# A change to a kernel

A Trainium2 kernel in raw Bass. Each change is traced through the code before it is run; then its result is given, and at the end why.

## The inputs

From the reference program:

~~~python
D_MODEL = 1024
BATCH = 1
SEQ = 512
DEPTH = 1
EPS = 1e-6
GLA_HEADS = 4
GLA_DK = 64
GLA_DV = 128
GLA_GATE_RANK = 16
GLA_TAU = 16.0
GLA_CHUNK = 64
DSA_HEADS = 8
DSA_Q_RANK = 256
DSA_KV_RANK = 128
DSA_HEAD_DIM = 64
DSA_V_DIM = 64
IDX_HEADS = 8
IDX_DIM = 32
DSA_TOPK_MAX = 256
Q_BLOCK = 128
MLSTM_HEADS = 4
MLSTM_DQK = 64
MLSTM_DV = 128
MLSTM_CONV = 4
MLSTM_CHUNK = 64
N_EXPERTS = 64
TOP_K = 6
N_GROUPS = 8
TOPK_GROUPS = 4
EXPERT_FF = 256
SHARED_FF = 256
ROUTED_SCALE = 2.5
TOKEN_BLOCK = 128
GLA_QK = GLA_HEADS * GLA_DK
GLA_V = GLA_HEADS * GLA_DV
DSA_V = DSA_HEADS * DSA_V_DIM
MLSTM_QK = MLSTM_HEADS * MLSTM_DQK
MLSTM_V = MLSTM_HEADS * MLSTM_DV
IN_SIZES = (GLA_QK, GLA_QK, GLA_V, GLA_V, GLA_GATE_RANK,
            DSA_Q_RANK, DSA_KV_RANK, IDX_DIM, IDX_HEADS,
            MLSTM_QK, MLSTM_QK, MLSTM_V, MLSTM_HEADS, MLSTM_HEADS, MLSTM_V,
            3 * D_MODEL)
N_IN = sum(IN_SIZES)
kernel_name = 'hybrid_gla_dsa_mlstm_moe'
~~~

The reference program's inputs, by name, type and shape:

~~~text
x: float32 [1, 512, 1024]
c: float32 [1, 1024]
ada_w: float32 [1, 1024, 6144]
ada_b: float32 [1, 6144]
norm_mix: float32 [1, 1024]
norm_ffn: float32 [1, 1024]
w_in: float32 [1, 1024, 6592]
gla_w_a2: float32 [1, 16, 256]
gla_b_a: float32 [1, 256]
gla_norm: float32 [1, 512]
dsa_norm_q: float32 [1, 256]
dsa_norm_kv: float32 [1, 128]
dsa_w_uq: float32 [1, 256, 8, 64]
dsa_w_uk: float32 [1, 128, 8, 64]
dsa_w_uv: float32 [1, 128, 8, 64]
dsa_w_qi: float32 [1, 256, 8, 32]
mlstm_conv: float32 [1, 4, 512]
mlstm_b_i: float32 [1, 4]
mlstm_b_f: float32 [1, 4]
mlstm_norm: float32 [1, 512]
w_up_a: float32 [1, 512, 1024]
w_up_b: float32 [1, 512, 1024]
w_up_c: float32 [1, 512, 1024]
w_o: float32 [1, 1024, 1024]
router_w: float32 [1, 1024, 64]
router_bias: float32 [1, 64]
exp_w_gate: float32 [1, 64, 1024, 256]
exp_w_up: float32 [1, 64, 1024, 256]
exp_w_down: float32 [1, 64, 256, 1024]
sh_w_gate: float32 [1, 1024, 256]
sh_w_up: float32 [1, 1024, 256]
sh_w_down: float32 [1, 256, 1024]
norm_final: float32 [1024]
~~~

## The kernel

This version passes the check below. Parts that the changes do not touch are left out, as marked.

~~~python
from contextlib import ExitStack
import numpy as np
import concourse.bass as bass
from concourse import mybir
F32 = mybir.dt.float32
F32R = mybir.dt.float32r
I32 = mybir.dt.int32
U32 = mybir.dt.uint32
ALU = mybir.AluOpType
ACT = mybir.ActivationFunctionType
AX = mybir.AxisListType.X
P = 128
BANKS = 8
EPS = 1e-6
NEG_MASK = -1e30
NEG_FUTURE = -1e38
NEG_TAKEN = -3e38
IN_SIZES = dict(qa=256, ka=256, va=512, ga=512, a_lr=16, cq=256, ckv=128, k_idx=32, w_idx=8,
                qc=256, kc=256, vc=512, ic=4, fc=4, oc=512, gates=3072)
COL = {}
_at = 0
for _n, _w in IN_SIZES.items():
    COL[_n] = _at
    _at += _w
def tile_cols(i, n=P):
    return slice(i * n, (i + 1) * n)
def merge_steps():
    return [(m, b) for m in range(0, 8, 2) for b in range(3)]
def wo_order():
    return [(i, q) for q in range(2) for i in range(4)] + [(i, q) for i in range(4) for q in (2, 3)]
def product_order():
# ... lines 32 to 83 left out
    out += [("sg0", "sg_ready", 1), ("su0", "actS_ready", 1)]
    out += [("tot", "tot_read", 1), ("sg1", "sg_ready", 2), ("ue", "ue_ready", 1), ("uc", "uc_ready", 1)]
    out += [(f"pos{i}", "slot_done", i + 1) for i in range(4)]
    out += [("lists", "lists_ready", 1), ("su1", "actS_ready", 2)]
    out += [(f"sd{i}{n}", "sd_read", 2 * i + n + 1) for i in range(4) for n in range(2)]
    return out
def hybrid_kernel(nc, a, out):
    T, D = a["x"].shape[1:]
    TT, KT = T // P, D // P
    E = a["router_w"].shape[2]
    FF = a["exp_w_gate"].shape[3]
    TOPK, GROUPS, TOPG = 6, 8, 4
    KEYS = T // 4
    UNITS = E + T * TOPK // P
# ... lines 98 to 102 left out
    with ctx:
        sems = {}
        def sem(name):
            if name not in sems:
                sems[name] = ctx.enter_context(nc.semaphore(name))
            return sems[name]
        def sb(name, shape, dt=F32):
            return ctx.enter_context(nc.sbuf_tensor(name, shape, dt))
        def sb_two(name, shape):
            with nc.sbuf_tensor(name, shape, F32) as plain:
                pass
            parts = sb(name + "_parts", shape, F32R)
            return plain, parts
        bank = [ctx.enter_context(nc.psum_tensor(f"bank{i}", [P, 512], F32)) for i in range(BANKS)]
# ... lines 117 to 120 left out
        RING = 3
        ring, ringp = sb_two("ring", [P, 2 * RING, 2048])
        arena, arenap = sb_two("arena", [P, 22528])
        ident = sb("ident", [P, P])
        ones = sb("ones", [P, P])
        causal = sb("causal", [P, P])
        before = sb("before", [P, P])
        future = sb("future", [P, P], I32)
        negc = sb("negc", [P, P])
        small = sb("small", [P, T])
# ... lines 131 to 143 left out
            def __init__(self, tensor, start=0, end=None):
                self.t, self.at, self.end = tensor, start, end
            def take(self, *shape, dt=F32, parts=P):
                n = int(np.prod(shape))
                assert self.end is None or self.at + n <= self.end, (self.at, n, self.end)
                v = self.t[0:parts, self.at:self.at + n]
                if dt not in (F32, F32R):
                    v = v.bitcast(dt)
                self.at += n
                if len(shape) == 2:
                    v = v.rearrange("p (a b) -> p a b", a=shape[0])
                elif len(shape) == 3:
                    v = v.rearrange("p (a b c) -> p a b c", a=shape[0], b=shape[1])
                elif len(shape) == 4:
                    v = v.rearrange("p (a b c d) -> p a b c d", a=shape[0], b=shape[1], c=shape[2])
                return v
        END = 22528
# ... lines 161 to 170 left out
        S = ra.take(2, TT, 2, P)
# ... lines 172 to 190 left out
        W = [rc.take(T) for _ in range(2)]
        SW = rc.take(TT, T)
# ... lines 193 to 207 left out
        rl = [rb1.take(T) for _ in range(2)]
        I_s = rb1.take(T)
        selm = craw[:, 0, :].bitcast(I32)
        wi0 = sb("wi0", [8, T])
        top8 = sb("top8", [P, 8])
        rb2 = Region(arena, rb.at, END)
        Pn, PT, olT = rb2.take(8, T), rb2.take(TT, T), rb2.take(8, T)
        L = [rb2.take(T) for _ in range(2)]
        nmax, psum = sb("nmax", [P, 8]), sb("psum", [P, 8])
        modB = arena[:, 18432:22528].rearrange("p (a b) -> p a b", a=4)
# ... lines 218 to 221 left out
        rm.at = 6144
# ... lines 223 to 236 left out
        for b in (1, 0):
            w_at[b] = rw_.at
            rw_.at += 6144
        def pieces(t, at):
            return [t[:, at + 2048 * k:at + 2048 * k + 2048] for k in range(3)]
        w_raw = [pieces(ringf, w_at[b]) for b in range(2)]
        w_lo = [pieces(ringp[:].rearrange("p s n -> p (s n)"), w_at[b]) for b in range(2)]
        w_hi = [pieces(arenap, 6144 * b) for b in range(2)]
        re.at = 12288
        nfin = re.take(D)
# ... lines 247 to 269 left out
        wk = sb("wk", [P, TT, 8])
        slotf, sloti = sb("slotf", [P, TOPK]), sb("sloti", [P, 3, TOPK], I32)
        placef = sb("placef", [P, 2, TOPK])
        row1 = sb("row1", [P, TT, TOPK])
        LISTS = UNITS + 2
        toks, rows_y, absent = (sb(n, [P, LISTS], I32) for n in ("toks", "rows_y", "absent"))
        is_row = [arena[:, at:at + TOPK * P].rearrange("p (k r) -> p k r", k=TOPK) for at in (14336, 15104)]
        is_unit = [v.rearrange("p (k u) -> p k u", k=TOPK)
                   for v in (arena[:, 13312:13312 + TOPK * LISTS], rr.take(TOPK * LISTS))]
        ucolf = sb("ucolf", [E, 1])
# ... lines 280 to 286 left out
        row_of = [sb(f"row_of{b}", [P, 1], I32) for b in range(2)]
        eall = sb("eall", [P, TT, 8])
        sgS = [oT[1][:, 2 + m, :] for m in range(2)]
        rs = Region(arena, 16384, 18432)
        actS, wtmp2 = rs.take(2, T), rs.take(T)
        yk = [arena[:, 6144 * b:6144 * b + 6144].rearrange("p (k n) -> p k n", k=TOPK) for b in range(2)]
        routed = [hT[:, 2 * b:2 * b + 2, :].rearrange("p a b -> p (a b)") for b in range(2)]
        sq_out = ring[:, 0:1, 0:D].rearrange("p a b -> p (a b)")
        h_dram = nc.dram_tensor("h_dram", [T, D], F32).ap()
        y_dram = nc.dram_tensor("y_dram", [T * TOPK, D], F32).ap()
# ... lines 297 to 299 left out
        splits = []
        def slot_view(n, off, *shape, t=ring, at=0):
            v = t[:, at + n % RING, off:off + int(np.prod(shape))]
            return v.rearrange("p (a b) -> p a b", a=shape[0])
        def load(name, parts, last, split=True):
            n = len(loads)
            loads.append((name, [(slot_view(n, off, *shape), src) for off, shape, src in parts], last))
            if split:
                splits.append(name)
        def load_cols(name, c, last, n=256):
            load(name, [(0, (8, n), w_in[:, :, c:c + n])], last)
        def load_cond(c):
            for h in range(2):
                load(f"adr{c}{h}", [(0, (4, 512), ada[:, 4 * h:4 * h + 4, 2048 + 512 * c:2560 + 512 * c])],
                     ("further_ready", 1 + 2 * c + h), split=False)
# ... lines 315 to 339 left out
        load("w_rt", [(0, (8, E), a["router_w"][0].rearrange("(p j) e -> p j e", j=8))], "rt3", split=False)
        load("w_shg", [(0, (8, 256), a["sh_w_gate"][0].rearrange("(p j) f -> p j f", j=8))], "sg1", split=False)
        load("w_shu", [(0, (8, 256), a["sh_w_up"][0].rearrange("(p j) f -> p j f", j=8))], "su1", split=False)
        load("w_shd", [(0, (2, D), a["sh_w_down"][0].rearrange("(p m) n -> p m n", m=2))], "sd31", split=False)
        load_at = {name: n for n, (name, _, _) in enumerate(loads)}
        landed = {}
        count = [0] * RING
        for n, (name, parts, _) in enumerate(loads):
            count[n % RING] += 16 * len(parts)
            landed[name] = (n % RING, count[n % RING])
        def loaded(eng, name):
            s, v = landed[name]
            eng.wait_ge(sem(f"ring_loaded{s}"), v)
        def ring_view(name, off, *shape):
            return slot_view(load_at[name], off, *shape)
        def hi_view(name, *shape):
            return slot_view(load_at[name], 0, *shape, t=ringp, at=RING)
        def lo_view(name, *shape):
            return slot_view(load_at[name], 0, *shape, t=ringp)
        def size_of(name):
            return int(np.prod(loads[load_at[name]][1][0][0].shape[1:]))
        def split_wait(eng, name, part):
            eng.wait_ge(sem(part), splits.index(name) + 1)
        def done(eng, name):
            n = number[name]
            eng.wait_ge(sem("products_done"), n + 1)
            return bank[n % BANKS]
# ... lines 367 to 376 left out
        GAPS = {"a_lr": 0, "w_idx": 32, "ic": 64, "fc": 96}
        SMALL_CLEARED, CONSTS_READY, A_CLEARED, C_CLEARED, B_CLEARED = range(1, 6)
# ... lines 379 to 382 left out
        NCONST = [0]
        @block.sync
        def _(sp):
            def const(dst, src):
                sp.dma_start(dst, src).then_inc(sem("consts_loaded"), 16)
                NCONST[0] += 16
            for name, n in (("down_used", 1), ("y_read", 2)):
                sp.sem_inc(sem(name), n)
            def rows(v, n):
                return v.rearrange("(r p) -> r p", p=P)[0:n]
# ... lines 393 to 415 left out
            def ring_load(n):
                name, parts, last = loads[n]
                if n >= RING:
                    last = loads[n - RING][2]
                    if isinstance(last, str):
                        sp.wait_ge(sem("products_done"), number[last] + 1)
                    else:
                        sp.wait_ge(sem(last[0]), last[1])
                for dst, src in parts:
                    sp.dma_start(dst, src).then_inc(sem(f"ring_loaded{n % RING}"), 16)
# ... lines 426 to 438 left out
                                 ).then_inc(sem("extra_loaded"), 16)
# ... lines 440 to 446 left out
                sp.dma_start(h_dram[P * i:P * i + P, :], h2[:, i, :]).then_inc(sem("h_stored"), 16)
            sp.wait_ge(sem("h_stored"), 16 * TT)
# ... lines 449 to 452 left out
            def load_piece(e, b, k):
                if k < 2:
                    dst = w_raw[b][k].rearrange("p (g j f) -> p g j f", g=2, j=4)
                    for g, w in enumerate(("exp_w_gate", "exp_w_up")):
                        src = a[w][0][bass.ds(e, 1)].rearrange("e (p j) f -> (e p) j f", j=8)[:, 4 * k:4 * k + 4, :]
                        sp.dma_start(dst[:, g, :, :], src).then_inc(sem(f"w_loaded{b}{k}"), 16)
                else:
                    src = a["exp_w_down"][0][bass.ds(e, 1)].rearrange("e (p m) n -> (e p) m n", m=2)
                    sp.dma_start(w_raw[b][2].rearrange("p (m n) -> p m n", m=2), src).then_inc(sem(f"w_loaded{b}2"), 16)
            def expert(u):
                return sp.value_load(uexp[0:1, bass.ds(u, 1)], min_val=0, max_val=E - 1)
# ... lines 464 to 470 left out
            with sp.Fori(0, more) as i:
                for b in range(2):
                    u = 2 * i + b
                    e = expert(u + 2)
                    for k in range(2):
                        sp.wait_ge(sem("gu_used"), 2 * u + k + 1)
                        load_piece(e, b, k)
                    e = expert(u + 1)
                    sp.wait_ge(sem("down_used"), u + 1)
                    load_piece(e, 1 - b, 2)
            e = expert(2 * more + 1)
            sp.wait_ge(sem("down_used"), 2 * more + 1)
            load_piece(e, 1, 2)
            for b in range(2):
                sp.wait_ge(sem(f"y_stored{b}"), 16 * more + 32)
            for i in range(TT):
                if i >= 2:
                    sp.wait_ge(sem("yk_used"), (TOPK - 1) * (i - 1))
                rows_ = y_dram.rearrange("(k t) n -> t k n", k=TOPK)[P * i:P * (i + 1)]
                for h in range(2):
                    k = slice(3 * h, 3 * h + 3)
                    sp.dma_start(yk[i % 2][:, k, :], rows_[:, k, :]).then_inc(sem(f"yk_loaded{i % 2}{h}"), 16)
            for i in range(TT):
                sp.wait_ge(sem("out_ready"), i + 1)
# ... lines 495 to 497 left out
        def _(pool):
            g = nc.gpsimd
            chain = [0]
            def link(ins):
                chain[0] += 1
                ins.then_inc(sem("pool_chain"), 1)
                pool.wait_ge(sem("pool_chain"), chain[0])
            g.memset(wsm, 0.0).then_inc(sem("cleared"), 1)
            g.memset(epsc[:], EPS)
# ... lines 507 to 527 left out
            def further_condition(c):
                for h in range(2):
                    loaded(pool, f"adr{c}{h}")
                    w = ring_view(f"adr{c}{h}", 0, 4, 512)
                    weights = cs[:, 4 * h:4 * h + 4].rearrange("p (j o) -> p j o", o=1).to_broadcast([P, 4, 512])
                    link(g.tensor_tensor(w, w, weights, ALU.mult))
                    link(g.tensor_tensor(w[:, 0:2, :], w[:, 0:2, :], w[:, 2:4, :], ALU.add))
                    if h == 0:
                        ins = g.tensor_tensor(cond[c], w[:, 0, :], w[:, 1, :], ALU.add)
                    else:
                        link(g.tensor_tensor(w[:, 0, :], w[:, 0, :], w[:, 1, :], ALU.add))
                        ins = g.tensor_tensor(cond[c], cond[c], w[:, 0, :], ALU.add)
                    ins.then_inc(sem("further_ready"), 1)
                    pool.wait_ge(sem("further_ready"), 2 * c + h + 1)
            pool.wait_ge(sem("hT_ready"), 8)
            pool.wait_ge(sem("small_ready"), 1)
            for t in (qE[0], qE[1], kE[0], kE[1], qcz[0], qcz[1], S):
                ins = g.memset(t, 0.0)
            ins.then_inc(sem("cleared"), 1)
            pool.wait_ge(sem("cs_ready"), 1)
            for c in range(3):
                further_condition(c)
            pool.wait_ge(sem("oTA_ready"), 4)
            pool.wait_ge(sem("mb_ready"), 3)
            g.memset(raw, 0.0)
            g.memset(ones4, 1.0)
# ... lines 554 to 556 left out
            for c in range(3, 6):
                further_condition(c)
            pool.wait_ge(sem("oTC_ready"), 4)
            g.iota(distv, pattern=[[1, 896]], base=-384, channel_multiplier=-1,
                   allow_small_or_imprecise_dtypes=True)
            g.memset(Dm, NEG_MASK).then_inc(sem("cleared"), 1)
            for c in range(6, 8):
                further_condition(c)
            pool.wait_ge(sem("x2_ready"), 4)
            pool.wait_ge(sem("lists_ready"), 1)
            for b in range(2):
                g.memset(row_of[b][:, :], T * TOPK)
                ins = g.memset(xg[b], 0.0)
            link(ins)
            pool.wait_ge(sem("h_stored"), 16 * TT)
            pool.wait_ge(sem("table_ready"), 1)
            more = pool.value_load(npair[0:1, 0:1], min_val=1, max_val=UNITS // 2 - 1)
            def gather(b):
                pool.sem_inc(sem("gathers_begun"), 1)
                g.indirect_dma_start(out=xg[b], out_offset=None, in_=h_dram[:, :],
                                     in_offset=bass.IndirectOffsetOnAxis(ap=tok_of[b][:, 0:1], axis=0),
                                     bounds_check=T - 1, oob_is_err=False).then_inc(sem(f"xg_loaded{b}"), 16)
            for b in range(2):
                g.indirect_dma_start(out=y_dram[:, :], out_offset=bass.IndirectOffsetOnAxis(ap=row_of[b][:, 0:1], axis=0),
                                     in_=xg[b], in_offset=None, bounds_check=T * TOPK - 1, oob_is_err=False
                                     ).then_inc(sem(f"y_stored{b}"), 16)
            def copy_list(dst, lists, u, n):
                g.tensor_copy(dst[:, :], lists[:, bass.ds(u, 1)]).then_inc(sem("list_copied"), 1)
                pool.wait_ge(sem("list_copied"), n)
            for b in range(2):
                copy_list(tok_of[b], toks, b, b + 1)
                gather(b)
            def scatter(b, u, stored, n):
                pool.wait_ge(sem(f"y_stored{b}"), stored)
                copy_list(row_of[b], rows_y, u, n)
                pool.wait_ge(sem("y_read"), 2 * u + 4)
                pool.sem_inc(sem("gathers_begun"), 1)
                g.indirect_dma_start(out=y_dram[:, :], out_offset=bass.IndirectOffsetOnAxis(ap=row_of[b][:, 0:1], axis=0),
                                     in_=ys[b], in_offset=None, bounds_check=T * TOPK - 1, oob_is_err=False
                                     ).then_inc(sem(f"y_stored{b}"), 16)
            pool.wait_ge(sem("turned"), 2)
            copy_list(tok_of[0], toks, 2, 3)
            gather(0)
            with pool.Fori(0, more) as i:
                for b in range(2):
                    u = 2 * i + b
                    pool.wait_ge(sem("turned"), 2 * u + 4)
                    copy_list(tok_of[1 - b], toks, u + 3, 4 * i + 2 * b + 4)
                    gather(1 - b)
                    scatter(b, u, 16 * i + 16, 4 * i + 2 * b + 5)
            for b in range(2):
                scatter(b, 2 * more + b, 16 * more + 16, 4 * more + 4 + b)
            pool.wait_ge(sem("xg_loaded0"), 16 * more + 32)
        @block.tensor
        def _(pe):
            mm = nc.tensor.matmul
            nxt = [0]
            def begin(name):
                n = nxt[0]
                assert products[n][0] == name, (products[n][0], name)
                nxt[0] += 1
                if n >= BANKS:
                    _, s, v = products[n - BANKS]
                    pe.wait_ge(sem(s), v)
                return bank[n % BANKS]
            def end(ins):
                ins.then_inc(sem("products_done"), 1)
# ... lines 624 to 627 left out
            def column_sums(name, c, sums):
                b = begin(name)
                pe.wait_ge(sem("cond_ready" if c < 4 else "further_ready"), 2 * (c % 4 if c < 4 else c - 4) + 2)
                for m in range(4):
                    ins = mm(b[:, m:m + 1], sums[:, tile_cols(m)], ones[:, 0:1], start=True, stop=True)
                end(ins)
# ... lines 634 to 654 left out
            def project(name, piece, m, hi=None, lo=None):
                b = begin(name)
                if piece:
                    n = size_of(piece) // 8
                    hi, lo = hi_view(piece, 8, n), lo_view(piece, 8, n)
                def tokens(j):
                    if name == "small":
                        pe.wait_ge(sem("hT_lo_ready"), j + 1)
                    return hT_hi[:, j, :], hT_lo[:, j, :]
                triple(b[:, :], 8, lambda j: (hi[:, j, tile_cols(m)], lo[:, j, tile_cols(m)]), tokens, name=piece)
            def project_rows(name, piece, i):
                b = begin(name)
                hi, lo = hi_view(piece, 8, 256), lo_view(piece, 8, 256)
                triple(b[:, 0:256], 8, lambda j: (hi[:, j, :], lo[:, j, :]),
                       lambda j: (hT_hi[:, j, tile_cols(i)], hT_lo[:, j, tile_cols(i)]), False, piece)
# ... lines 670 to 745 left out
            def mean_square(h):
                pe.wait_ge(sem("squares_ready"), h + 5)
                b = begin(f"msC{h}")
                end(mm(b[:, :], ones[:, :], sqC, start=True, stop=True))
# ... lines 750 to 790 left out
            pe.wait_ge(sem("extra_loaded"), 64)
# ... lines 792 to 857 left out
            for n, (m, br) in enumerate(merge_steps()):
# ... lines 859 to 866 left out
                if n < 8:
                    b = begin(f"mr{n}")
                    pe.wait_ge(sem("diag_ready"), n + 1)
                    end(mm(b[:, :], ones[:, :], cond_merge[n % 2], start=True, stop=True))
            pe.wait_ge(sem("mT_lo_ready"), 8)
# ... lines 872 to 891 left out
            loaded(pe, "w_shg")
            loaded(pe, "w_shu")
            wg, wu = ring_view("w_shg", 0, 8, 256), ring_view("w_shu", 0, 8, 256)
            def shared_up(name, w, m):
                b = begin(name)
                for j in range(8):
                    ins = mm(b[:, :], w[:, j, :].rearrange("p (f m) -> p m f", m=2)[:, m, :], hT[:, j, :],
                             start=(j == 0), stop=(j == 7))
                end(ins)
            shared_up("sg0", wg, 0)
            shared_up("su0", wu, 0)
            pe.wait_ge(sem("mall_ready"), TT)
# ... lines 904 to 918 left out
                    ins = mm(b[:, 0:E], before[:, :] if q == i else ones[:, :], mall[:, q, :],
                             start=(q == 0), stop=(q == i))
                end(ins)
            b = begin("lists")
            for i in range(TT):
                pe.wait_ge(sem("place_ready"), i + 1)
                for k in range(TOPK):
                    ins = mm(b[:, 0:LISTS], is_row[i % 2][:, k, :], is_unit[i % 2][:, k, :], start=(i == 0 and k == 0),
                             stop=(i == TT - 1 and k == TOPK - 1))
                ins.then_inc(sem("place_used"), 1) if i < TT - 1 else end(ins)
            shared_up("su1", wu, 1)
            loaded(pe, "w_shd")
            wd = ring_view("w_shd", 0, 2, D)
            pe.wait_ge(sem("actS_ready"), 2)
            for i in range(TT):
                for n in range(2):
                    b = begin(f"sd{i}{n}")
                    for m in range(2):
                        ins = mm(b[:, :], actS[:, m, tile_cols(i)], wd[:, m, 512 * n:512 * n + 512],
                                 start=(m == 0), stop=(m == 1))
                    end(ins)
            assert nxt[0] == len(products)
            for _, s, v in products[-BANKS:]:
                pe.wait_ge(sem(s), v)
            pe.wait_ge(sem("table_ready"), 1)
            more = pe.value_load(npair[0:1, 0:1], min_val=1, max_val=UNITS // 2 - 1)
            def turn(c, half):
                rows = xg[c].rearrange("t (p j) -> t j p", j=8)
                for q in range(4):
                    ins = nc.tensor.transpose(bank[half][:, tile_cols(q)], rows[:, 4 * half + q, :], ident[:, :])
                ins.then_inc(sem("turned"), 1)
            def gate_up(v, c):
                out_gu = bank[2 + c][:, :].rearrange("p (g f) -> p g f", g=2)
                for k in range(2):
# ... lines 953 to 961 left out
                    for j in range(4):
                        ins = mm(out_gu, xe_hi[c][:, tile_cols(4 * k + j)], lo[:, :, j, :], start=False,
                                 stop=(k == 1 and j == 3))
                    ins.then_inc(sem("gu_used"), 1)
            def act_turn(v, c):
                pe.wait_ge(sem("acte_ready"), v + 1)
                rows = acte[c].rearrange("t (p m) -> t m p", m=2)
                for m in range(2):
                    ins = nc.tensor.transpose(bank[6][:, tile_cols(m)], rows[:, m, :], ident[:, :])
                ins.then_inc(sem("acte_turned"), 1)
            def down(u, b):
                hi, lo = (w[b][2].rearrange("p (m n) -> p m n", m=2) for w in (w_hi, w_lo))
                pe.wait_ge(sem("ae_hi_ready"), u + 1)
                pe.wait_ge(sem("ae_lo_ready"), u + 1)
                pe.wait_ge(sem("down_hi_ready"), u + 1)
                pe.wait_ge(sem("down_lo_ready"), u + 1)
                pe.wait_ge(sem("y_read"), 2 * u + 2)
                for n in range(2):
                    terms = [(t[b][:, m, :], w[:, m, 512 * n:512 * n + 512]) for m in range(2)
                             for t, w in ((ae_hi, hi), (ae_lo, hi), (ae_hi, lo))]
                    for q, (s_, w) in enumerate(terms):
                        ins = mm(bank[4 + n][:, :], s_, w, start=(q == 0), stop=(q == 5))
                    ins.then_inc(sem("down_used" if n else "y_begun"), 1)
# ... lines 985 to 1002 left out
            down(2 * more, 0)
            act_turn(2 * more + 1, 1)
            down(2 * more + 1, 1)
        @block.scalar
        def _(act):
            A = nc.scalar.activation
            chain = [0]
            def link(ins):
                chain[0] += 1
                ins.then_inc(sem("act_chain"), 1)
                act.wait_ge(sem("act_chain"), chain[0])
# ... lines 1014 to 1017 left out
            for i in range(TT):
                link(A(junk, x[:, i, :], ACT.Square, accum_out=stat[:, i:i + 1]))
            A(stat[:, 4:8], stat[:, 0:4], ACT.Sqrt, scale=1.0 / D, bias=epsc[:, 0:1]).then_inc(sem("rms_ready"), 1)
            act.wait_ge(sem("rstd_ready"), 1)
            for i in range(TT):
                A(xn[:, i, :], x[:, i, :], ACT.Copy, scale=stat[:, 8 + i:9 + i]).then_inc(sem("xn_ready"), 1)
            def split_hi(name):
                loaded(act, name)
                n = size_of(name)
                A(hi_view(name, 1, n), ring_view(name, 0, 1, n), ACT.Copy).then_inc(sem("hi_split"), 1)
            act.wait_ge(sem("consts_loaded"), NCONST[0])
            A(wsm_hi, wsm, ACT.Copy).then_inc(sem("few_hi_ready"), 1)
            for name in ("w_qa", "w_ka", "w_va0"):
                split_hi(name)
# ... lines 1032 to 1103 left out
            def root_c(h):
                b = done(act, f"msC{h}")
                if h:
                    act.wait_ge(sem("oTC_ready"), h)
                A(rsC, b[:, :], ACT.Sqrt, scale=1.0 / P, bias=epsc[:, 0:1]).then_inc(sem("root_ready"), 1)
# ... lines 1109 to 1207 left out
            for m in range(2):
                b = done(act, f"sg{m}")
                A(sgS[m], b[:, :], ACT.Silu).then_inc(sem("sg_ready"), 1)
            act.wait_ge(sem("table_ready"), 1)
            more = act.value_load(npair[0:1, 0:1], min_val=1, max_val=UNITS // 2 - 1)
            def weights_hi(n, c, k):
                act.wait_ge(sem(f"w_loaded{c}{k}"), n)
                A(w_hi[c][k], w_raw[c][k], ACT.Copy).then_inc(sem("gu_hi_ready" if k < 2 else "down_hi_ready"), 1)
            def turned(v, c):
                for half in range(2):
                    act.wait_ge(sem("turned"), 2 * v + half + 1)
                    A(xe_hi[c][:, 512 * half:512 * half + 512], bank[half][:, :], ACT.Copy).then_inc(sem("xe_hi_ready"), 1)
            def gated(v, c):
                act.wait_ge(sem("gu_used"), 2 * v + 2)
                A(sge[c], bank[2 + c][:, 0:FF], ACT.Silu).then_inc(sem("sge_ready"), 1)
            def act_turned(u, b):
                act.wait_ge(sem("acte_turned"), u + 1)
                A(ae_hi[b], bank[6][:, 0:FF].rearrange("p (m t) -> p m t", m=2), ACT.Copy
                  ).then_inc(sem("ae_hi_ready"), 1)
            def store_y(u, b, stored):
                act.wait_ge(sem(f"y_stored{b}"), stored)
                for n in range(2):
                    if n:
                        act.wait_ge(sem("down_used"), u + 2)
                    else:
                        act.wait_ge(sem("y_begun"), u + 1)
                    A(ys[b][:, 512 * n:512 * n + 512], bank[4 + n][:, :], ACT.Copy).then_inc(sem("y_read"), 1)
            for k in range(2):
                weights_hi(32, 0, k)
            act.wait_ge(sem("x_added"), 8)
            turned(0, 0)
            weights_hi(32, 1, 0)
            gated(0, 0)
# ... lines 1241 to 1256 left out
            act_turned(2 * more + 1, 1)
            weights_hi(16 * more + 16, 1, 2)
            store_y(2 * more + 1, 1, 16 * more + 16)
            def first_choice(i):
                act.wait_ge(sem(f"yk_loaded{i % 2}0"), 16 * (i // 2 + 1))
                if i >= 2:
                    act.wait_ge(sem("x4_ready"), i - 1)
                A(routed[i % 2], yk[i % 2][:, 0, :], ACT.Copy, scale=wk[:, i, 0:1]).then_inc(sem("first_ready"), 1)
            first_choice(0)
            for i in range(TT):
                if i < TT - 1:
                    first_choice(i + 1)
                act.wait_ge(sem("x4_ready"), i + 1)
                link(A(sq_out, x[:, i, :], ACT.Square, accum_out=stat[:, i:i + 1]))
                A(stat[:, 4 + i:5 + i], stat[:, i:i + 1], ACT.Sqrt, scale=1.0 / D, bias=epsc[:, 0:1]).then_inc(sem("rms_ready"), 1)
        @block.vector
        def _(dve):
            v = nc.vector
            chain = [0]
            def link(ins):
                chain[0] += 1
                ins.then_inc(sem("dve_chain"), 1)
                dve.wait_ge(sem("dve_chain"), chain[0])
# ... lines 1280 to 1311 left out
            def further_columns(c):
                b = done(dve, f"mb{c}")
                v.tensor_copy(modcol[:, 4 * c:4 * c + 4], b[:, 0:4]).then_inc(sem("mb_ready"), 1)
            def split_lo(name):
                n = size_of(name)
                split_wait(dve, name, "hi_split")
                v.tensor_tensor(lo_view(name, 1, n), ring_view(name, 0, 1, n), hi_view(name, 1, n).bitcast(F32),
                                ALU.subtract).then_inc(sem("lo_split"), 1)
# ... lines 1320 to 1378 left out
            def level_arg(l):
                h = (P // 2) >> l
                cv = cum.rearrange("p f t -> p (f t)").rearrange("p (n b) -> p n b", b=2 * h)
                av = arg[l % 2].rearrange("p f t -> p (f t)").rearrange("p (n b) -> p n b", b=2 * h)
                ref = cv[:, :, h - 1:h].to_broadcast([P, 1024 // (2 * h), h])
                if l == 0:
                    dve.wait_ge(sem("kdE_ready"), 1)
                v.tensor_tensor(av[:, :, 0:h], ref, cv[:, :, 0:h], ALU.subtract)
                v.tensor_tensor(av[:, :, h:2 * h], cv[:, :, h:2 * h], ref, ALU.subtract).then_inc(sem("arg_ready"), 1)
            def level_mul(l):
                h = (P // 2) >> l
                dve.wait_ge(sem("E_ready"), l + 1)
                if l >= 2:
                    dve.wait_ge(sem("products_done"), number[f"scA{l - 2}3"] + 1)
                def halves(t):
                    return t.rearrange("p f t -> p (f t)").rearrange("p (n b) -> p n b", b=2 * h)
                v.tensor_tensor(halves(kE[l % 2])[:, :, 0:h], halves(kT)[:, :, 0:h], halves(decay)[:, :, 0:h], ALU.mult)
                v.tensor_tensor(halves(qE[l % 2])[:, :, h:2 * h], halves(qT)[:, :, h:2 * h],
                                halves(decay)[:, :, h:2 * h], ALU.mult).then_inc(sem("level_ready"), 1)
            def level_merge(l):
                m = level_mask[:, l:l + 1, :].to_broadcast([P, 4, P])
                for g in range(4):
                    b = done(dve, f"scA{l}{g}")
                    if l:
                        dve.wait_ge(sem("intra_done"), 4 * (l - 1) + g + 1)
                    tp = g % 2
                    v.copy_predicated(S[:, g // 2, 2 * tp:2 * tp + 2, :, :].rearrange("p i f t -> p (i f) t"), m,
                                      b[:, :].rearrange("p (n t) -> p n t", t=P)).then_inc(sem("intra_done"), 1)
# ... lines 1407 to 1484 left out
            def latent(n):
                b = done(dve, f"cl{n}")
                v.tensor_copy(craw[:, n, :], b[:, :]).then_inc(sem("craw_ready"), 1)
            def finish_c(h):
                dve.wait_ge(sem("root_ready"), h + 5)
                link(v.reciprocal(hD, rsC))
                link(v.scalar_tensor_tensor(out=hD, in0=hC, scalar=par[:, 33 + h:34 + h], in1=hD, op0=ALU.mult,
                                            op1=ALU.mult))
                dve.wait_ge(sem("outgate_ready"), h + 5)
                v.tensor_tensor(oT[2][:, h, :], hD, soc[:, h, :], ALU.mult).then_inc(sem("oTC_ready"), 1)
                dve.wait_ge(sem("oTC_ready"), h + 1)
            for h in range(4):
                def arg_c(j):
                    n = 4 * h + j
                    bm = done(dve, f"bm{h}")
                    if n >= 2:
                        dve.wait_ge(sem("W_ready"), n - 1)
                    v.tensor_scalar(argC[n % 2][:, 0:T - P * j], bm[:, P * j:T], ucol[:, j, h:h + 1], 0.0,
                                    ALU.subtract, ALU.max).then_inc(sem("argC_ready"), 1)
# ... lines 1504 to 1551 left out
            for i in range(1, TT):
                N = P * (i + 1)
# ... lines 1554 to 1574 left out
            for n in range(-1, 8):
# ... lines 1576 to 1583 left out
                if n < 7:
                    i, g = divmod(n + 1, 2)
                    N = P * (i + 1)
# ... lines 1587 to 1606 left out
            def diagonals(c):
                cols_ = modcol[:, 4 * c:4 * c + 4].rearrange("p (m o) -> p m o", o=1).to_broadcast([P, 4, P])
                if c >= 2:
                    done(dve, f"mr{c - 2}")
                v.tensor_tensor(cond_merge[c % 2].rearrange("p (m t) -> p m t", m=4),
                                ident[:, :].rearrange("p (o t) -> p o t", o=1).to_broadcast([P, 4, P]), cols_,
                                ALU.mult).then_inc(sem("diag_ready"), 1)
# ... lines 1614 to 1645 left out
                    dve.wait_ge(sem("extra_loaded"), 96)
# ... lines 1647 to 1717 left out
            def shared_act(m):
                dve.wait_ge(sem("sg_ready"), m + 1)
                b = done(dve, f"su{m}")
                v.tensor_tensor(actS[:, m, :], b[:, :], sgS[m], ALU.mult).then_inc(sem("actS_ready"), 1)
            shared_act(0)
            b = done(dve, "tot")
            link(v.tensor_scalar(ntile, b[:, 0:E], 0.0, None, ALU.is_gt))
# ... lines 1725 to 1732 left out
            link(v.tensor_tensor(base, uend, ntile, ALU.subtract))
            v.tensor_scalar(base, base, float(P), None, ALU.mult).then_inc(sem("uend_ready"), 1)
            dve.wait_ge(sem("uend_ready"), 1)
            b = done(dve, "ue")
            v.tensor_copy(ucolf[:, :], b[0:E, 0:1]).then_inc(sem("ue_ready"), 1)
            dve.wait_ge(sem("ue_ready"), 1)
            v.tensor_scalar(ucmp[:, :], iota_u, ucolf[:, 0:1], None, ALU.is_ge).then_inc(sem("ucmp_ready"), 1)
            b = done(dve, "uc")
            v.tensor_scalar(uexp[:, :], b[0:1, 0:96], float(E - 1), None, ALU.min).then_inc(sem("uc_ready"), 1)
            link(v.tensor_scalar(npf[:, :], iota_e[0:1], 2.0, uend[0:1, E - 1:E], ALU.mult, ALU.is_lt))
            link(v.tensor_reduce(npg[:, :], npf[:, :], AX, ALU.add))
            v.tensor_scalar(npair[:, :], npg[:, :], -1.0, None, ALU.add).then_inc(sem("table_ready"), 1)
            for i in range(TT):
                b = done(dve, f"pos{i}")
# ... lines 1747 to 1755 left out
                def spread(v_, n):
                    return v_.rearrange("p (k o) -> p k o", o=1).to_broadcast([P, TOPK, n])
# ... lines 1758 to 1770 left out
            link(v.tensor_scalar(toks[:, :], rows_y[:, :], T - 1, None, ALU.bitwise_and))
            v.tensor_tensor(toks[:, :], toks[:, :], absent[:, :], ALU.add).then_inc(sem("lists_ready"), 1)
            shared_act(1)
            def weights_lo(u, c, k):
                if k < 2:
                    dve.wait_ge(sem("gu_hi_ready"), 2 * u + k + 1)
                else:
                    dve.wait_ge(sem("down_hi_ready"), u + 1)
                v.tensor_tensor(w_lo[c][k], w_raw[c][k], w_hi[c][k].bitcast(F32), ALU.subtract
                                ).then_inc(sem("gu_lo_ready" if k < 2 else "down_lo_ready"), 1)
            for k in range(2):
                weights_lo(0, 0, k)
            for i in range(TT):
                for n in range(2):
                    b = done(dve, f"sd{i}{n}")
                    v.tensor_tensor(wtmp2, b[:, :], modB[:, 3, 512 * n:512 * n + 512], ALU.mult).then_inc(sem("sd_read"), 1)
                    dve.wait_ge(sem("sd_read"), 2 * i + n + 1)
                    dst = x[:, i, 512 * n:512 * n + 512]
                    v.tensor_tensor(dst, dst, wtmp2, ALU.add).then_inc(sem("x_added"), 1)
                    dve.wait_ge(sem("x_added"), 2 * i + n + 1)
            dve.wait_ge(sem("table_ready"), 1)
            dve.wait_ge(sem("x_added"), 8)
            more = dve.value_load(npair[0:1, 0:1], min_val=1, max_val=UNITS // 2 - 1)
            def turned(u, c):
                for half in range(2):
                    dve.wait_ge(sem("xe_hi_ready"), 2 * u + half + 1)
                    s_ = slice(512 * half, 512 * half + 512)
                    v.tensor_tensor(xe_lo[c][:, s_], bank[half][:, :], xe_hi[c][:, s_].bitcast(F32), ALU.subtract
                                    ).then_inc(sem("xe_lo_ready"), 1)
            def gated(u, c):
                dve.wait_ge(sem("sge_ready"), u + 1)
                v.tensor_tensor(acte[c], bank[2 + c][:, FF:2 * FF], sge[c], ALU.mult).then_inc(sem("acte_ready"), 1)
            def act_turned(u, b):
                dve.wait_ge(sem("ae_hi_ready"), u + 1)
                v.tensor_tensor(ae_lo[b], bank[6][:, 0:FF].rearrange("p (m t) -> p m t", m=2), ae_hi[b].bitcast(F32),
                                ALU.subtract).then_inc(sem("ae_lo_ready"), 1)
# ... lines 1807 to 1824 left out
            weights_lo(2 * more + 1, 1, 2)
            dve.wait_ge(sem("extra_loaded"), 112)
            def final_norm(i):
                dve.wait_ge(sem("rms_ready"), i + 6)
                link(v.reciprocal(stat[:, 4 + i:5 + i], stat[:, 4 + i:5 + i]))
                v.scalar_tensor_tensor(out=x[:, i, :], in0=x[:, i, :], scalar=stat[:, 4 + i:5 + i], in1=nfin,
                                       op0=ALU.mult, op1=ALU.mult).then_inc(sem("out_ready"), 1)
            n = 0
            for i in range(TT):
                r_ = routed[i % 2]
                dve.wait_ge(sem("first_ready"), i + 1)
                for k in range(1, TOPK):
                    n += 1
                    dve.wait_ge(sem(f"yk_loaded{i % 2}{k // 3}"), 16 * (i // 2 + 1))
                    v.scalar_tensor_tensor(out=r_, in0=yk[i % 2][:, k, :], scalar=wk[:, i, k:k + 1], in1=r_,
                                           op0=ALU.mult, op1=ALU.add).then_inc(sem("yk_used"), 1)
                    dve.wait_ge(sem("yk_used"), n)
                link(v.tensor_tensor(r_, r_, modB[:, 3, :], ALU.mult))
                v.tensor_tensor(x[:, i, :], x[:, i, :], r_, ALU.add).then_inc(sem("x4_ready"), 1)
                dve.wait_ge(sem("x4_ready"), i + 1)
                if i:
                    final_norm(i - 1)
            final_norm(TT - 1)
_INS = ['x', 'c', 'ada_w', 'ada_b', 'norm_mix', 'norm_ffn', 'w_in', 'gla_w_a2', 'gla_b_a', 'gla_norm',
# ... lines 1849 to 1851 left out
def kernel(**inputs):
# ... lines 1853 to 1858 left out
    for name in _INS:
        v = _np.ascontiguousarray(inputs[name])
        arrays[f"in_{name}"] = v
        aps[name] = nc.dram_tensor(f"in_{name}", v.shape, _mybir.dt.from_np(v.dtype), kind="ExternalInput").ap()
    shape = inputs["x"].shape
    out = nc.dram_tensor("out_0", shape, _mybir.dt.float32, kind="ExternalOutput").ap()
# ... lines 1865 to 1868 left out
~~~

## The check

Each version is built for the chip and then run in the instruction-level simulator with its race detector on. The run must end, and the outputs must be finite and agree with the reference within bounds. A version can fail by a data race, a semaphore race, a deadlock, NaN or inf, wrong values, a read of memory that it has not written, or a refusal by the build. The simulator fills memory that was never written with NaN and refuses most reads of bytes that still belong to an earlier tile.

## Change 1, to the kernel above

~~~diff
--- before.py
+++ after.py
@@ -84,8 +84,7 @@
     out += [("sg0", "sg_ready", 1), ("su0", "actS_ready", 1)]
     out += [("tot", "tot_read", 1), ("sg1", "sg_ready", 2), ("ue", "ue_ready", 1), ("uc", "uc_ready", 1)]
     out += [(f"pos{i}", "slot_done", i + 1) for i in range(4)]
-    out += [("lists", "lists_ready", 1), ("su1", "actS_ready", 2)]
-    out += [(f"sd{i}{n}", "sd_read", 2 * i + n + 1) for i in range(4) for n in range(2)]
+    out += [("su1", "actS_ready", 2), ("lists", "lists_ready", 1)]
     return out
 def hybrid_kernel(nc, a, out):
     T, D = a["x"].shape[1:]
@@ -208,7 +207,8 @@
         rl = [rb1.take(T) for _ in range(2)]
         I_s = rb1.take(T)
         selm = craw[:, 0, :].bitcast(I32)
-        wi0 = sb("wi0", [8, T])
+        wi0_all = sb("wi0", [P, T])
+        wi0 = wi0_all[0:8, :]
         top8 = sb("top8", [P, 8])
         rb2 = Region(arena, rb.at, END)
         Pn, PT, olT = rb2.take(8, T), rb2.take(TT, T), rb2.take(8, T)
@@ -240,6 +240,8 @@
         def pieces(t, at):
             return [t[:, at + 2048 * k:at + 2048 * k + 2048] for k in range(3)]
         w_raw = [pieces(ringf, w_at[b]) for b in range(2)]
+        w_shd = w_raw[0][0].rearrange("p (m n) -> p m n", m=2)
+        diag = w_raw[0][1].rearrange("p (i k t) -> p i k t", i=TT, t=P)
         w_lo = [pieces(ringp[:].rearrange("p s n -> p (s n)"), w_at[b]) for b in range(2)]
         w_hi = [pieces(arenap, 6144 * b) for b in range(2)]
         re.at = 12288
@@ -273,7 +275,7 @@
         row1 = sb("row1", [P, TT, TOPK])
         LISTS = UNITS + 2
         toks, rows_y, absent = (sb(n, [P, LISTS], I32) for n in ("toks", "rows_y", "absent"))
-        is_row = [arena[:, at:at + TOPK * P].rearrange("p (k r) -> p k r", k=TOPK) for at in (14336, 15104)]
+        is_row = [arena[:, at:at + TOPK * P].rearrange("p (k r) -> p k r", k=TOPK) for at in (16384, 17152)]
         is_unit = [v.rearrange("p (k u) -> p k u", k=TOPK)
                    for v in (arena[:, 13312:13312 + TOPK * LISTS], rr.take(TOPK * LISTS))]
         ucolf = sb("ucolf", [E, 1])
@@ -287,8 +289,7 @@
         row_of = [sb(f"row_of{b}", [P, 1], I32) for b in range(2)]
         eall = sb("eall", [P, TT, 8])
         sgS = [oT[1][:, 2 + m, :] for m in range(2)]
-        rs = Region(arena, 16384, 18432)
-        actS, wtmp2 = rs.take(2, T), rs.take(T)
+        actS = [small, wi0_all]
         yk = [arena[:, 6144 * b:6144 * b + 6144].rearrange("p (k n) -> p k n", k=TOPK) for b in range(2)]
         routed = [hT[:, 2 * b:2 * b + 2, :].rearrange("p a b -> p (a b)") for b in range(2)]
         sq_out = ring[:, 0:1, 0:D].rearrange("p a b -> p (a b)")
@@ -340,7 +341,6 @@
         load("w_rt", [(0, (8, E), a["router_w"][0].rearrange("(p j) e -> p j e", j=8))], "rt3", split=False)
         load("w_shg", [(0, (8, 256), a["sh_w_gate"][0].rearrange("(p j) f -> p j f", j=8))], "sg1", split=False)
         load("w_shu", [(0, (8, 256), a["sh_w_up"][0].rearrange("(p j) f -> p j f", j=8))], "su1", split=False)
-        load("w_shd", [(0, (2, D), a["sh_w_down"][0].rearrange("(p m) n -> p m n", m=2))], "sd31", split=False)
         load_at = {name: n for n, (name, _, _) in enumerate(loads)}
         landed = {}
         count = [0] * RING
@@ -481,11 +481,14 @@
             e = expert(2 * more + 1)
             sp.wait_ge(sem("down_used"), 2 * more + 1)
             load_piece(e, 1, 2)
+            sp.wait_ge(sem("gu_used"), 4 * more + 1)
+            sp.dma_start(w_shd, a["sh_w_down"][0].rearrange("(p m) n -> p m n", m=2)).then_inc(sem("extra_loaded"), 16)
             for b in range(2):
                 sp.wait_ge(sem(f"y_stored{b}"), 16 * more + 32)
             for i in range(TT):
                 if i >= 2:
-                    sp.wait_ge(sem("yk_used"), (TOPK - 1) * (i - 1))
+                    sp.wait_ge(sem("yk_used"), 4 * (i - 1))
+                    sp.wait_ge(sem("sum_ready"), i - 1)
                 rows_ = y_dram.rearrange("(k t) n -> t k n", k=TOPK)[P * i:P * (i + 1)]
                 for h in range(2):
                     k = slice(3 * h, 3 * h + 3)
@@ -563,12 +566,10 @@
             for c in range(6, 8):
                 further_condition(c)
             pool.wait_ge(sem("x2_ready"), 4)
-            pool.wait_ge(sem("lists_ready"), 1)
             for b in range(2):
                 g.memset(row_of[b][:, :], T * TOPK)
                 ins = g.memset(xg[b], 0.0)
             link(ins)
-            pool.wait_ge(sem("h_stored"), 16 * TT)
             pool.wait_ge(sem("table_ready"), 1)
             more = pool.value_load(npair[0:1, 0:1], min_val=1, max_val=UNITS // 2 - 1)
             def gather(b):
@@ -583,6 +584,8 @@
             def copy_list(dst, lists, u, n):
                 g.tensor_copy(dst[:, :], lists[:, bass.ds(u, 1)]).then_inc(sem("list_copied"), 1)
                 pool.wait_ge(sem("list_copied"), n)
+            pool.wait_ge(sem("h_stored"), 16 * TT)
+            pool.wait_ge(sem("lists_ready"), 1)
             for b in range(2):
                 copy_list(tok_of[b], toks, b, b + 1)
                 gather(b)
@@ -892,12 +895,13 @@
             loaded(pe, "w_shg")
             loaded(pe, "w_shu")
             wg, wu = ring_view("w_shg", 0, 8, 256), ring_view("w_shu", 0, 8, 256)
-            def shared_up(name, w, m):
-                b = begin(name)
-                for j in range(8):
+            def shared_part(b, w, m, j0, j1):
+                for j in range(j0, j1):
                     ins = mm(b[:, :], w[:, j, :].rearrange("p (f m) -> p m f", m=2)[:, m, :], hT[:, j, :],
                              start=(j == 0), stop=(j == 7))
-                end(ins)
+                return ins
+            def shared_up(name, w, m):
+                end(shared_part(begin(name), w, m, 0, 8))
             shared_up("sg0", wg, 0)
             shared_up("su0", wu, 0)
             pe.wait_ge(sem("mall_ready"), TT)
@@ -919,24 +923,17 @@
                     ins = mm(b[:, 0:E], before[:, :] if q == i else ones[:, :], mall[:, q, :],
                              start=(q == 0), stop=(q == i))
                 end(ins)
+            bs = begin("su1")
             b = begin("lists")
             for i in range(TT):
+                ins = shared_part(bs, wu, 1, 2 * i, 2 * i + 2)
+                if i == TT - 1:
+                    end(ins)
                 pe.wait_ge(sem("place_ready"), i + 1)
                 for k in range(TOPK):
                     ins = mm(b[:, 0:LISTS], is_row[i % 2][:, k, :], is_unit[i % 2][:, k, :], start=(i == 0 and k == 0),
                              stop=(i == TT - 1 and k == TOPK - 1))
                 ins.then_inc(sem("place_used"), 1) if i < TT - 1 else end(ins)
-            shared_up("su1", wu, 1)
-            loaded(pe, "w_shd")
-            wd = ring_view("w_shd", 0, 2, D)
-            pe.wait_ge(sem("actS_ready"), 2)
-            for i in range(TT):
-                for n in range(2):
-                    b = begin(f"sd{i}{n}")
-                    for m in range(2):
-                        ins = mm(b[:, :], actS[:, m, tile_cols(i)], wd[:, m, 512 * n:512 * n + 512],
-                                 start=(m == 0), stop=(m == 1))
-                    end(ins)
             assert nxt[0] == len(products)
             for _, s, v in products[-BANKS:]:
                 pe.wait_ge(sem(s), v)
@@ -1003,6 +1000,24 @@
             down(2 * more, 0)
             act_turn(2 * more + 1, 1)
             down(2 * more + 1, 1)
+            def shared_down(i):
+                for n in range(2):
+                    for m in range(2):
+                        mm(bank[2 * i + n][:, :], actS[m][:, tile_cols(i)], w_shd[:, m, 512 * n:512 * n + 512],
+                           start=(m == 0), stop=False)
+            pe.wait_ge(sem("extra_loaded"), 128)
+            for i in (0, 1, 3):
+                shared_down(i)
+            pe.wait_ge(sem("y_read"), 4 * more + 6)
+            shared_down(2)
+            for i in range(TT):
+                pe.wait_ge(sem("wkdiag_ready"), 3 * i + 3)
+                pe.wait_ge(sem(f"yk_loaded{i % 2}0"), 16 * (i // 2 + 1))
+                for n in range(2):
+                    for k in range(3):
+                        ins = mm(bank[2 * i + n][:, :], diag[:, i, k, :], yk[i % 2][:, k, 512 * n:512 * n + 512],
+                                 start=False, stop=(k == 2))
+                ins.then_inc(sem("sum_ready"), 1)
         @block.scalar
         def _(act):
             A = nc.scalar.activation
@@ -1234,7 +1249,7 @@
                     A(ys[b][:, 512 * n:512 * n + 512], bank[4 + n][:, :], ACT.Copy).then_inc(sem("y_read"), 1)
             for k in range(2):
                 weights_hi(32, 0, k)
-            act.wait_ge(sem("x_added"), 8)
+            act.wait_ge(sem("actS_ready"), 2)
             turned(0, 0)
             weights_hi(32, 1, 0)
             gated(0, 0)
@@ -1257,15 +1272,7 @@
             act_turned(2 * more + 1, 1)
             weights_hi(16 * more + 16, 1, 2)
             store_y(2 * more + 1, 1, 16 * more + 16)
-            def first_choice(i):
-                act.wait_ge(sem(f"yk_loaded{i % 2}0"), 16 * (i // 2 + 1))
-                if i >= 2:
-                    act.wait_ge(sem("x4_ready"), i - 1)
-                A(routed[i % 2], yk[i % 2][:, 0, :], ACT.Copy, scale=wk[:, i, 0:1]).then_inc(sem("first_ready"), 1)
-            first_choice(0)
-            for i in range(TT):
-                if i < TT - 1:
-                    first_choice(i + 1)
+            for i in range(TT):
                 act.wait_ge(sem("x4_ready"), i + 1)
                 link(A(sq_out, x[:, i, :], ACT.Square, accum_out=stat[:, i:i + 1]))
                 A(stat[:, 4 + i:5 + i], stat[:, i:i + 1], ACT.Sqrt, scale=1.0 / D, bias=epsc[:, 0:1]).then_inc(sem("rms_ready"), 1)
@@ -1718,7 +1725,7 @@
             def shared_act(m):
                 dve.wait_ge(sem("sg_ready"), m + 1)
                 b = done(dve, f"su{m}")
-                v.tensor_tensor(actS[:, m, :], b[:, :], sgS[m], ALU.mult).then_inc(sem("actS_ready"), 1)
+                v.tensor_tensor(actS[m][:, :], b[:, :], sgS[m], ALU.mult).then_inc(sem("actS_ready"), 1)
             shared_act(0)
             b = done(dve, "tot")
             link(v.tensor_scalar(ntile, b[:, 0:E], 0.0, None, ALU.is_gt))
@@ -1780,16 +1787,7 @@
                                 ).then_inc(sem("gu_lo_ready" if k < 2 else "down_lo_ready"), 1)
             for k in range(2):
                 weights_lo(0, 0, k)
-            for i in range(TT):
-                for n in range(2):
-                    b = done(dve, f"sd{i}{n}")
-                    v.tensor_tensor(wtmp2, b[:, :], modB[:, 3, 512 * n:512 * n + 512], ALU.mult).then_inc(sem("sd_read"), 1)
-                    dve.wait_ge(sem("sd_read"), 2 * i + n + 1)
-                    dst = x[:, i, 512 * n:512 * n + 512]
-                    v.tensor_tensor(dst, dst, wtmp2, ALU.add).then_inc(sem("x_added"), 1)
-                    dve.wait_ge(sem("x_added"), 2 * i + n + 1)
             dve.wait_ge(sem("table_ready"), 1)
-            dve.wait_ge(sem("x_added"), 8)
             more = dve.value_load(npair[0:1, 0:1], min_val=1, max_val=UNITS // 2 - 1)
             def turned(u, c):
                 for half in range(2):
@@ -1829,13 +1827,24 @@
                 link(v.reciprocal(stat[:, 4 + i:5 + i], stat[:, 4 + i:5 + i]))
                 v.scalar_tensor_tensor(out=x[:, i, :], in0=x[:, i, :], scalar=stat[:, 4 + i:5 + i], in1=nfin,
                                        op0=ALU.mult, op1=ALU.mult).then_inc(sem("out_ready"), 1)
+            dve.wait_ge(sem("gu_used"), 4 * more + 2)
+            for i in range(TT):
+                for k in range(3):
+                    v.tensor_scalar(diag[:, i, k, :], ident[:, :], wk[:, i, k:k + 1], None, ALU.mult
+                                    ).then_inc(sem("wkdiag_ready"), 1)
             n = 0
             for i in range(TT):
                 r_ = routed[i % 2]
-                dve.wait_ge(sem("first_ready"), i + 1)
-                for k in range(1, TOPK):
+                dve.wait_ge(sem("sum_ready"), i + 1)
+                dve.wait_ge(sem(f"yk_loaded{i % 2}1"), 16 * (i // 2 + 1))
+                for h in range(2):
+                    s_ = slice(512 * h, 512 * h + 512)
                     n += 1
-                    dve.wait_ge(sem(f"yk_loaded{i % 2}{k // 3}"), 16 * (i // 2 + 1))
+                    v.scalar_tensor_tensor(out=r_[:, s_], in0=yk[i % 2][:, 3, s_], scalar=wk[:, i, 3:4],
+                                           in1=bank[2 * i + h][:, :], op0=ALU.mult, op1=ALU.add).then_inc(sem("yk_used"), 1)
+                dve.wait_ge(sem("yk_used"), n)
+                for k in range(4, TOPK):
+                    n += 1
                     v.scalar_tensor_tensor(out=r_, in0=yk[i % 2][:, k, :], scalar=wk[:, i, k:k + 1], in1=r_,
                                            op0=ALU.mult, op1=ALU.add).then_inc(sem("yk_used"), 1)
                     dve.wait_ge(sem("yk_used"), n)
~~~

### Trace

1. Hunks in order.
   - Products: `su1` moves before `lists`; the `sd` products go.
   - `wi0` becomes an 8-partition view of `wi0_all` [128, 512].
   - `w_shd` and `diag` are views of `w_raw[0][0]` and `w_raw[0][1]`.
   - `is_row` moves to arena 16384 and 17152.
   - `actS` becomes `[small, wi0_all]`; `wtmp2` and the ring load of `w_shd` go.
   - SP: a late `w_shd` DMA on `extra_loaded`; the `yk` reuse waits change.
   - Pool: the `lists_ready` wait moves below the `xg` memset, and the `h_stored` wait, already below it, moves further down.
   - PE: `su1` is interleaved with `lists`; a tail is added with `shared_down` and diagonal matmuls over banks 0 to 7.
   - ACT: `x_added` is replaced by `actS_ready`; `first_choice` goes.
   - DVE: the `sd` block goes, `diag` is built, and the combine starts from PSUM.

2. Product order. The tail is sg0, su0, tot, sg1, ue, uc, pos0..pos3, su1, lists. `begin("su1")` waits for tot's reader and `begin("lists")` for sg1's. The groups use adjacent banks. At i=0,1,2,3 `shared_part` covers j=0-1, 2-3, 4-5, 6-7, with start only at j=0 and stop only at j=7. At i=3 `end(ins)` for su1 precedes the `lists` end, so `products_done` follows the numbering. DVE's `lists` reader comes first and needs only `number["lists"]+1`. No cycle appears.

3. Views. `w_raw[0][0]` has 2048 columns, m=2 by 1024. `w_raw[0][1]` splits as 4 x 4 x 128 = 2048, of which k=0..2 are written and read. LISTS = 64+24+2 = 90, and the two `is_row` buffers of 768 end at 17920, below `modB` at 18432. The extra 120 partitions of `wi0_all` cost no more columns. All `actS` columns are written by `shared_act` before PE reads them.

4. Is `w_raw[0][0]` free at the new DMA? `ring` and `ringp` share bytes, so `w_lo[0][0]` is in place there. Gate/up increments `gu_used` twice per unit; unit 2*more, k=0 gives 2*(2*more)+1 = 4*more+1, exactly SP's wait. With more=1 it is 5, the first half of unit 2. The loop's last b=0 load was for unit 2*more, so nothing reloads it. Piece 1 needs 4*more+2, which is DVE's wait before `diag`. Both fit the printed increments; the hi and lo waits inside gate_up are left out.

5. Are the banks free for the tail? Banks 0 and 1 are read by `turned` on ACT and DVE, and gate_up consumes their results. Banks 2 and 3 are read by `gated`; `act_turn` waits for `acte_ready`. Bank 6 is read into `ae_hi` and `ae_lo`; `down` waits for both. Bank 7 belongs to a product whose reader was awaited. Banks 4 and 5 need the last `store_y`: 2 initial counts plus 2 for each of 2*more+2 units is 4*more+6, the value awaited before `shared_down(2)`. These accesses close.

6. Accumulation. `start=(m == 0)` opens each bank, later matmuls have `start=False`, and k=2 has stop. The Trainium skill's PSUM page says a first matmul clears the bits over its bank and quadrants and later ones add; one group per bank respects that. Matmuls complete in program order, so `sum_ready` on n=1, k=2 covers both banks. DVE then reads 2*i and 2*i+1 while PE moves to another pair. The STT has one PSUM tensor input, which is legal.

7. `yk` reuse. DVE makes 2 half-row increments for k=3, then one each for k=4 and 5: 4 per tile. SP at i=2 waits for 4 and `sum_ready` 1; at i=3 for 8 and 2. PE waits for the first half, DVE for the second. Both readers are covered. `x4_ready` protects `routed`, and multiplying the joint sum by `modB[:, 3, :]` keeps the arithmetic.

8. Does DVE see initialized `diag`, and PE all of it? For i=0 PE waits for 3, for i=3 for 12; DVE issues 12 writes. `wkdiag_ready` has a single producer. This closes.

9. Pool move. `xg` is now cleared before `lists_ready` and possibly before `h_stored`. Its address, and that of `h2`, is left out, so overlap with `is_unit` or stored rows cannot be decided. Copies of `toks` still follow `lists_ready`, and gathers follow `h_stored`. SP's initial expert-load waits over the old ring slots are also left out.

10. `extra_loaded`. Earlier waits are 64 on PE, then 96 and 112 on DVE. The 112 wait protects `nfin`, just before `final_norm` is defined. The new DMA adds 16 more, for 128. Can its increments arrive before the wait for 112 is passed? SP issues it after `gu_used >= 4*more+1` and `down_used >= 2*more+1`. DVE must still execute the last unit's lo work, including `weights_lo(2*more+1, 1, 2)`, before its 112 wait. That weight piece is itself issued by SP immediately before the new DMA. So the 112 wait is not ordered before the new DMA.

11. Could the seventh load be known complete by then anyway? In the printed lines SP never waits on `extra_loaded`; `gu_used`, `down_used` and the piece waits are on other semaphores than that of `nfin`. Its issue line is left out, but its only printed consumer is DVE's 112 wait. The Trainium skill's DMA page says completion is not FIFO per issuing engine, and that two in-flight DMAs sharing a semaphore can fill a threshold before the earlier one lands. Thus from 96, increments of `nfin` and of `w_shd` can both contribute to reaching 112. PE's wait for 128 is a total and is sound; DVE's intermediate wait is not identified with one DMA. Long elapsed time makes a wrong read unlikely but gives no ordering.

12. Weighing. Bank reuse, counts and values trace cleanly. The concrete fault is the shared `extra_loaded`: DVE's 112 can be met by different DMA increments. It is a possible ordering on the machine and is what a semaphore race check would name. The hidden `xg` placement and a possible omitted SP wait are the remaining uncertainties. The forecast is a semaphore race.

Verdict before the run: it fails with a semaphore race (chance of passing: 30 in 100).

### Result

The version passed the check. It also gave the right result on a Trainium2 chip.

## Why change 1 passed

A near version failed with a data race:

~~~text
RaceCondition: Single-core race (core 0)
READ(ring) without proper synchronization with prior op WRITE(ring) which is DVE instruction #1245, but this READ is only synchronized with DVE instructions through #1244.
Prior Instruction I-7482 : DVE TensorScalarPtr wait:S[gu_used]>=R[DVE_tmp_7479] out=[dt.float32@ring_set+8192:[[12288, 128], [1, 128]]] in=[dt.float32@ident_set:[[128, 128], [1, 128]], dt.float32@wk_set:[[32, 128], [1, 1]]] op0=AluOpType.mult reverse0=False op1=AluOpType.bypass reverse1=False apply_transpose=False is_tensor_scalar_addr=False is_scalar_tensor_tensor=False is_tensor_tensor_scan=False negate_second_output=False 
[cut]
~~~

From that version to this one:

~~~diff
--- before.py
+++ after.py
@@ -1011,6 +1011,6 @@
             pe.wait_ge(sem("y_read"), 4 * more + 6)
             shared_down(2)
-            pe.wait_ge(sem("diag_ready"), 1)
-            for i in range(TT):
+            for i in range(TT):
+                pe.wait_ge(sem("wkdiag_ready"), 3 * i + 3)
                 pe.wait_ge(sem(f"yk_loaded{i % 2}0"), 16 * (i // 2 + 1))
                 for n in range(2):
@@ -1831,6 +1831,6 @@
             for i in range(TT):
                 for k in range(3):
-                    ins = v.tensor_scalar(diag[:, i, k, :], ident[:, :], wk[:, i, k:k + 1], None, ALU.mult)
-            ins.then_inc(sem("diag_ready"), 1)
+                    v.tensor_scalar(diag[:, i, k, :], ident[:, :], wk[:, i, k:k + 1], None, ALU.mult
+                                    ).then_inc(sem("wkdiag_ready"), 1)
             n = 0
             for i in range(TT):
~~~

The easiest place to break is the hand-over of `diag` from DVE to PE. PE waits `pe.wait_ge(sem("wkdiag_ready"), 3 * i + 3)`, and each of the 12 writes increments that semaphore. Tile 0 waits for 3, tile 3 for 12. No printed line outside this hand-over uses the name.

The near version waited `pe.wait_ge(sem("diag_ready"), 1)`. `diagonals(c)` already increments `diag_ready`, and PE had waited for it with `n + 1` up to 8 during the merge. The late wait for 1 was therefore already met and ordered nothing.

The message fits. Its prior instruction waits on `gu_used`, writes `ring_set+8192` and multiplies `ident_set` by `wk_set`, so it is a `diag` write, likely the first. The READ, likely the PE matmul on `diag[:, i, k, :]`, was synchronized only through DVE #1244, one instruction earlier.

The rule comes from the code and the message: a threshold that earlier increments have passed orders nothing new.

Some other hand-overs can be counted in printed lines; the placement of `xg` and the order behind the wait for 112 on `extra_loaded` cannot. `4 * more + 1` on `gu_used` frees piece 0 before the `w_shd` DMA, and `4 * more + 2` frees piece 1 before `diag`. `y_read` at `4 * more + 6` frees banks 4 and 5.

The trace in hindsight. The forecast was wrong. Step 11 turned the absence of a printed SP wait on `extra_loaded` into a finding, although it said that the seventh load's issue line is left out. It assumed that nothing there orders that load before the `w_shd` DMA. The printed lines could support only an open question about `dve.wait_ge(sem("extra_loaded"), 112)`. They cannot close it: the DMA page's hazard of two in-flight DMAs sharing a semaphore is real. Neither the simulator pass nor one correct chip run shows which ordering closes it.

Step 12 then placed this possible fault above everything that had closed. The passing version contains the suspected lines, and the check named no race.

Step 8 did visit the place that mattered and closed it correctly, but "`wkdiag_ready` has a single producer" does not by itself rule out earlier increments. It did not compare with `diag_ready`, printed in `diagonals(c)`, which shows why a separate name or an awaited value above the earlier increments was needed. The counts in steps 2 to 7 recount correctly.

To carry over. When a change adds a late hand-over on a semaphore, check whether that name already has earlier increments and whether the awaited value exceeds them. A fault that needs an unprinted line to be absent should stay an open question.
